# A change to a kernel

A Trainium2 kernel in raw Bass. Each change is traced through the code before it is run; then its result is given, and at the end why.

## The inputs

From the reference program:

~~~python
D_MODEL = 1024
BATCH = 1
SEQ = 256
DEPTH = 2
GRID_W = 64
CTX_LEN = 256
HEAD_DIM = 64
N_HEADS_A = 8
N_KV_A = 2
N_HEADS_B = 8
N_HEADS_C = 8
N_KV_C = 2
MIX_WIDTH = HEAD_DIM * (N_HEADS_A + N_HEADS_B + N_HEADS_C)
Q_BLOCK = 128
NB_ROWS = 8
NB_COLS = 16
WINDOW = 128
ROPE_THETA = 10000.0
EPS = 1e-6
IN_SIZES = (
    N_HEADS_A * HEAD_DIM, N_KV_A * HEAD_DIM, N_KV_A * HEAD_DIM,
    N_HEADS_B * HEAD_DIM, N_HEADS_B * HEAD_DIM, N_HEADS_B * HEAD_DIM,
    N_HEADS_C * HEAD_DIM, N_KV_C * HEAD_DIM, N_KV_C * HEAD_DIM,
    MIX_WIDTH,
)
IN_WIDTH = sum(IN_SIZES)
NSA_HEADS = 8
NSA_KV_GROUPS = 2
NSA_REP = NSA_HEADS // NSA_KV_GROUPS
CMP_LEN = 32
CMP_STRIDE = 16
CMP_HIDDEN = 128
SEL_BLOCK = 64
SEL_TOPK = 16
WINDOW_2 = 512
MOBA_HEADS = 8
MOBA_BLOCK = 256
MOBA_TOPK = 3
D_FF = 2816
NEG = -1e30
TINY = 1e-30
FORCE_BONUS = 1e4
NSA_WIDTH = NSA_HEADS * HEAD_DIM
NSA_KV_WIDTH = NSA_KV_GROUPS * HEAD_DIM
MOBA_WIDTH = MOBA_HEADS * HEAD_DIM
def setup_inputs(seed=0):
    out = dict(first_inputs(seed))
    for name, value in second_inputs(seed + 1).items():
        if name != "x":
            out[name + "_2"] = value
    return out
def setup_inputs(seed=0):
    import zlib
    import numpy as np
    out = dict(_drawn_inputs(seed))
    spreads = {}
    factors = {'q_norm_a': 8.0,
     'k_norm_a': 8.0,
     'rpb_b': 8.0,
     'sink_c': 8.0,
     'ffn1_norm_2': 8.0,
     'mix_norm_2': 8.0,
     'cmpk_pos_2': 8.0,
     'cmpv_pos_2': 12.953,
     'ffn2_norm_2': 8.0,
     'final_norm_2': 31.999}
    for name, (base, spread) in spreads.items():
        noise = np.random.default_rng([zlib.crc32(name.encode()), seed]).standard_normal(out[name].shape)
        drawn = base * np.exp(spread * noise) if base else spread * noise
        out[name] = __import__('jax').numpy.asarray(drawn.astype(out[name].dtype))
    for name, factor in factors.items():
        out[name] = (out[name] * factor).astype(out[name].dtype)
    return out
~~~

## The kernel

This version passes the check below. Parts that the changes do not touch are left out, as marked.

~~~python
from contextlib import ExitStack
from dataclasses import asdict, dataclass
import numpy as np
import concourse.bass as bass
from concourse import mybir
F32 = mybir.dt.float32
F32R = mybir.dt.float32r
ACT = mybir.ActivationFunctionType
ALU = mybir.AluOpType
AX = mybir.AxisListType
P = 128
D = 1024
KT = D // P
T = 256
TT = T // P
HD = 64
# ... lines 17 to 19 left out
GRID_W = 64
# ... lines 21 to 103 left out
def plan():
    one = {}
    at = dict.fromkeys(COUNTED, 0)
    for l in range(LAYERS):
        for s in block1_stages(l):
            s.at = dict(at)
            one[s.name, l] = s
# ... lines 111 to 123 left out
    return one, two, start, per_layer
# ... lines 125 to 153 left out
def qkv_places(mixer, j):
    if mixer == "B":
        return [((Q1, K1, V1)[j // 2], (j % 2) * PW, 0, PW)]
    return [(Q1, j * PW, 0, PW)] if j < 2 else [(K1, 0, 0, P), (V1, 0, P, P)]
def bcast(ap, axis, n):
    dims = [list(d) for d in ap.ap]
    return bass.AP(ap.tensor, ap.offset, dims[:axis] + [[0, n]] + dims[axis:])
ROPED2 = 2 * LAYERS
def turn_slots(m, nq):
    if m == "B":
        slots = [[("k", 0), ("k", 1), ("k", 2)], [("k", 3), ("q", 0), ("q", 1)], [("q", 2), ("q", 3)], []]
    elif m == "C":
        slots = [[("q", 2), ("q", 3)], [("k", 0), ("k", 1)], [("q", 0), ("q", 1)], []]
        slots = slots if nq == 4 else [slots[2], slots[1], [], []]
    else:
        slots = [[], [("q", 0), ("q", 1)], [("k", 0), ("k", 1), ("q", 2), ("q", 3)], []]
    return [[x for x in slot if x[0] == "k" or x[1] < nq] for slot in slots]
def late_gate(m, l):
    return 0 if (m, l) == ("A", 1) else 3 * l + "ABC".index(m) + 1 - l
ENTRY = LAYERS
RESTS = 3
DVE_START2, DVE_LAYER = 163, 73
POOL_ENTRY = 7
PANELS = START2["panels"] + LAYERS * PER_LAYER["panels"]
SPARE = 2
assert START2["panels"] % 2 == 0 and PER_LAYER["panels"] % 2 == 0
assert START2["steps"] % 2 == 0 and PER_LAYER["steps"] % 2 == 0
CONST = {}
_at = 0
for _name, _n in (("ones", P), ("sel", 2), ("eps", 1), ("ident", P),
                  ("cos1", TT * HD), ("sin1", TT * HALF), ("nsin1", TT * HALF),
                  ("cos2", TT * HALF), ("sin2", TT * HALF), ("nsin2", TT * HALF),
                  ("cosc", HALF), ("sinc", HALF), ("nsinc", HALF),
                  ("cmp_add", TT * NCMP), ("cmp_keep", TT * NCMP), ("head_of", NH), ("fold", 32), ("mask", 896)):
# ... lines 188 to 198 left out
Q1, K1, V1 = 0, 2048, 4096
Q2, KC2, KS2, VS2, M2 = 0, 1024, 1536, 2048, 2560
PT0 = 0
def program(nc, ctx, xin, smallg, small1, small2, consts, rpb, weights, out):
# ... lines 203 to 213 left out
    tok = sb("token_major", 3 * 2048)
# ... lines 215 to 241 left out
    psum = ctx.enter_context(nc.psum_tensor("bank", [P, 8 * 512], F32))
# ... lines 243 to 246 left out
    ident, ones, eps = const("ident"), const("ones"), const("eps")
# ... lines 248 to 275 left out
    scores, negmax, exped, normed = sem("scores"), sem("negmax"), sem("exped"), sem("probs_normed")
# ... lines 277 to 294 left out
    dve_chain, act_chain = sem("dve_chain"), sem("act_chain")
    stored = sem("stored")
    L = PER_LAYER
    grows = {
# ... lines 299 to 306 left out
        scores: (L["units"], 0), negmax: (L["units"], 0), exped: (L["units"], 0), normed: (L["units"], 0),
# ... lines 308 to 312 left out
        cm_pe: (5, 0), cm_act: (4, 0), cm_dve: (4, 0), cm_keys: (1, 0), dve_chain: (DVE_LAYER, 0),
# ... lines 314 to 323 left out
    class Chain:
        def __init__(self, s):
            self.s, self.n = s, 0
        def next(self):
            self.n += 1
            return now(self.s, self.n)
# ... lines 330 to 335 left out
    def compress_rows(j):
        return tok[:, 5632 + j * P:5632 + (j + 1) * P]
    def compress_weights(j, q):
        if j == 0:
            return tok[:, 3584 + q * P:3584 + (q + 1) * P]
        part, c = (bias, q * P) if q < 8 else (work, 2048 + (q - 8) * P) if q < 12 else (gates, 1280 + (q - 12) * P)
        return part[:, c:c + P]
    def compress_input(j, q):
        base = windows[:, j * 512 + q:j * 512 + q + 1]
        return bass.AP(base.tensor, base.offset, [list(base.ap[0]), [16, 32]])
    def step_banks(s):
        return banks[2 * (s % 2)], banks[2 * (s % 2) + 1]
    def first_panel(n):
        parts = ((raw[:, PAN:2 * PAN],), (gates[:, :],), (tok[:, PAN:2 * PAN],), (bias[:, :], tok[:, 4608:5632]))[n % 4]
# ... lines 350 to 358 left out
    def x_first(kt):
        return tok[:, kt % 4 * 512:(kt % 4 + 1) * 512]
    def head_squares(n, c):
        return tile4(gates[:, c * n:(c + 1) * n], 2)
    def x_normed(kt):
        return tok[:, kt * 512:(kt + 1) * 512]
# ... lines 365 to 377 left out
    def with_rest(hi):
        return bass.AP(hi.tensor, hi.offset, [list(hi.ap[0]), [NACT, 2], [1, T]])
# ... lines 380 to 387 left out
    gate_rows, windows = tok[:, 5632:6144], tok[:, M2:M2 + 1024]
# ... lines 389 to 393 left out
    class Unit:
        parts: list
        segs: list
        masks: list
        blocks: list
        bias: tuple = None
    @dataclass
    class Step:
        units: list
        copies: list
        adds: list
# ... lines 405 to 407 left out
        deferred: list
# ... lines 409 to 416 left out
    def attention_plan(blk, mixer, with_ctx):
        steps, pairs = [], []
        def val(tt, col):
            base = V1 + tt * 512 + col
            return tok[:, base:base + HD]
# ... lines 422 to 464 left out
        for p in range(NPAIR):
            g = p // 2
            for qt in range(TT):
# ... lines 468 to 475 left out
                for k in range(2):
                    for b in range(qt + 1):
                        for e in range(2):
                            v = VS2 + b * 256 + k * P + g * HD
                            adds.append((e, tok[:, v:v + HD], e * 512 + (2 * k + b) * P, P, qt * P, False))
# ... lines 481 to 483 left out
        for p in range(NPAIR):
# ... lines 485 to 491 left out
            for b in range(2):
                for e in range(2):
                    c = M2 + 1024 + (2 * p + e) * HD + b * 1536
                    adds.append((e, tok[:, c:c + HD], e * 512 + b * T + b * P, T - b * P, b * P, b == 0))
# ... lines 496 to 498 left out
    def merge_gate_place(r):
# ... lines 500 to 502 left out
        return tile4((gates[:, 0:512], gates[:, 512:1024], tok[:, M2 + 3072:M2 + 3584], tok[:, M2:M2 + 512])[j], 2)
    def head_part(j, wctx):
        return (Q1, j * PW, 4, 4 if wctx else 2) if j < 2 else (K1, 0, 2, 4)
# ... lines 506 to 512 left out
    def mask_at(c, kind):
        if kind == "near":
            return [(c, T, 0, 640)]
        if kind == "le":
            return [(c, P, HD, 256), (c + HD, HD, 2 * HD, 384)]
        return [(c, HD, HD, 448), (c, P, 2 * HD, 512)]
    def stat(u, field, n):
        a = (u % 8) * 8 + field
        return stats[:, a:a + n]
# ... lines 522 to 530 stand in the diff
        return banks[4 + b % 3]
    def probs(u):
        return work[:, (u % 4) * 512:(u % 4) * 512 + 512]
    def probsT(g):
        return tok[:, PT0 + (g % 2) * 1024:PT0 + (g % 2) * 1024 + 1024]
    def by_head(ap, c, n):
        return ap.rearrange("p (e q) -> p e q", e=2)[:, :, c:c + n]
    def gated(p):
        return work[:, 2048 + (p % 2) * T:2048 + (p % 2) * T + T]
# ... lines 540 to 564 left out
    def _(sp):
# ... lines 566 to 588 left out
        for layer in range(LAYERS):
            Place.layer = layer
            first = layer * L["panels"]
            for i, n in enumerate(RAWS):
# ... lines 593 to 597 left out
                if m == cmp0:
                    sp.dma_start(gates[:, 1792:1792 + KT * 32], weights[first + NSA_G][:, 0:KT * 32]).then_inc(gates_in, 16)
                    sp.dma_start(tok[:, 3584:3584 + PAN], weights[first + kv0 + 1]).then_inc(compress_in[0], 16)
                if n == TWO["nsa_q"].at["panels"]:
                    for q0, q1 in ((0, 8), (8, 12), (12, 16)):
                        to = compress_weights(1, q0)
                        to = bass.AP(to.tensor, to.offset, [list(to.ap[0]), [1, (q1 - q0) * P]])
                        sp.dma_start(to, weights[first + kv0 + 3][:, q0 * P:q1 * P]).then_inc(compress_in[1], 16)
# ... lines 606 to 611 left out
    def _(pool):
# ... lines 613 to 619 left out
        chain = Chain(pool_chain)
# ... lines 621 to 626 left out
        def add_a(k, j):
            pool.wait_ge(sqa_ready, now(sqa_ready, 4 * (k - 1) + j + 1))
            pool.tensor_tensor(squares_a(0), squares_a(0), squares_a(j), ALU.add).then_inc(pool_chain, 1)
            pool.wait_ge(pool_chain, chain.next())
        def halves_a():
            pool.tensor_tensor(squares_a(0)[:, 0:T], squares_a(0)[:, 0:T], squares_a(0)[:, T:2 * T], ALU.add).then_inc(acca_ready, 1)
        def add_b(k, j):
            pool.wait_ge(sqb_ready, 4 * (k - 1) + j + 1)
            pool.tensor_tensor(squares_b(0), squares_b(0), squares_b(j), ALU.add).then_inc(pool_chain, 1)
            pool.wait_ge(pool_chain, chain.next())
# ... lines 637 to 666 left out
        for kt in range(KT):
            pool.tensor_scalar(x_of(kt), x_of(kt), smg[:, kt:kt + 1], None, ALU.mult).then_inc(pool_chain, 1)
            pool.wait_ge(pool_chain, chain.next())
# ... lines 670 to 680 left out
    def _(act):
        chain = Chain(act_chain)
# ... lines 683 to 707 left out
        def modulate_first(k, n):
            st = ONE["ada", 0]
            def rows(j):
                begin(st.at["steps"] + j)
                r = ROWS0 + (j % 2) * PW
                act.activation(tok[:, r:r + PW], banks[5 + j % 2][:, 0:PW], ACT.Copy).then_inc(freed, 1)
            for t in range(KT // 2):
# ... lines 715 to 718 left out
                for kt in (2 * t, 2 * t + 1):
                    for part, normed in ((0, lat_normed), (1, ctx_normed)):
                        act.wait_ge(normed, kt + 1)
# ... lines 722 to 768 left out
        def attention(blk, mixer, with_ctx, st):
# ... lines 770 to 772 left out
            for i in range(len(steps) + 5):
# ... lines 774 to 785 left out
                if 0 <= j < len(steps):
# ... lines 787 to 790 left out
                    for c, n in steps[j].copies:
                        o = act.activation(by_head(probsT(g), c, n), by_head(prob_banks, c, n), ACT.Copy)
                    o.then_inc(probT_out, 1)
                if i < len(steps):
                    g = g0 + i
                    for e, un in enumerate(steps[i].units):
# ... lines 797 to 800 left out
                        for k, (c, w, sink, _) in enumerate(un.segs):
                            if sink is not None:
                                a = SMALL1["sink"][0] + st.layer * NSMALL1 + sink
                                act.activation(stat(u, 6 + k, 1), sm1[:, a:a + 1], ACT.Exp, bias=stat(u, k, 1))
                            x = act.activation(probs(u)[:, c:c + w], score_bank(u, st)[:, c:c + w], ACT.Exp,
                                               bias=stat(u, k, 1), accum_out=stat(u, 2 + k, 1))
# ... lines 807 to 831 left out
        for l in range(LAYERS):
# ... lines 833 to 845 left out
            for m in MIX1:
                def qkv(m):
                    st = ONE["qkv" + m, l]
                    s, tiles = st.at["steps"] - 1, st.at["tiles"]
                    for j in range(st.panels):
# ... lines 851 to 855 left out
                        if j - 1 in pairs_of(m):
                            sec = (Q1, K1, V1)[j // 2]
                            last = token_tiles(m, j - 1, wctx) - 1
                            act.wait_ge(freed, s)
                            for tt in range(last + 1):
                                act.wait_ge(*((tile_done, tiles + tt + 1) if tt < last else (tick, PANEL_TICK[n])))
                                e = act.activation(tok[:, sec + tt * 512:sec + (tt + 1) * 512], step_banks(s)[tt % 2][:, :], ACT.Copy)
# ... lines 863 to 963 left out
        for layer in range(LAYERS):
# ... lines 965 to 1015 left out
            q0, kv0, m0 = (TWO[x].at["panels"] for x in ("nsa_q", "nsa_kv", "moba_qkv"))
# ... lines 1017 to 1029 left out
            def tokens(name, c):
# ... lines 1031 to 1036 left out
                for tt in range(TT):
                    act.wait_ge(*((tick, now(tick, PANEL_TICK[n])) if tt else (tile_done, now(tile_done, st.at["tiles"] + c + 1))))
                    bank, scale = step_banks(s)[tt], rcol[:, tt:tt + 1]
                    if name == "nsa_q":
                        e = act.activation(tok[:, Q2 + tt * 512:Q2 + (tt + 1) * 512], bank[:, :], ACT.Identity, scale=scale)
                    elif name == "nsa_kv":
                        dst = tok[:, KS2:KS2 + 1024].rearrange("p (c t w) -> p c t w", c=2, t=2)[:, :, tt, :]
                        e = act.activation(dst.rearrange("p c (j w) -> p c j w", j=2),
                                           bank[:, :].rearrange("p (j c w) -> p c j w", j=2, c=2), ACT.Identity, scale=scale)
                    else:
                        a = M2 + tt * 1536 + c * 512
                        e = act.activation(tok[:, a:a + 512], bank[:, :], ACT.Identity, scale=scale)
# ... lines 1049 to 1053 left out
            def compress_gelu(j):
                act.wait_ge(folded, now(folded, j + 2))
                dst, src = glu[:, 0:32], step_banks(TWO["nsa_kv"].at["steps"] + 2 * j + 1)[1][:, 0:32]
                if j == 1:
                    dst = glu[:, 32:32 + P].rearrange("p (g r c) -> p g r c", g=2, r=4)
                    src = bcast(src.rearrange("p (g c) -> p g c", g=2), 2, 4)
# ... lines 1060 to 1146 left out
    def _(dve):
        chain = Chain(dve_chain)
# ... lines 1149 to 1162 left out
        def inverse(dst, k):
            dve.wait_ge(std_ready, now(std_ready, k))
            return dve.reciprocal(dst, dst)
        def second_norm(k):
            st = ONE["wout" + MIX1[-1], 0]
            n = st.at["panels"] + 3
            def normed(kt):
# ... lines 1170 to 1181 left out
            normed(0)
            normed(1)
            latents_lo(0)
            normed(2)
# ... lines 1186 to 1189 left out
            normed(4)
            latents_lo(3)
            normed(6)
# ... lines 1193 to 1222 left out
        def modulate_first(k, n):
# ... lines 1224 to 1232 left out
            for part in range(2):
                inverse(inv[part], part + 1).then_inc(dve_chain, 1)
                dve.wait_ge(dve_chain, chain.next())
            dve.wait_ge(small1_in, 16)
            for t in range(KT // 2):
                pair_modulation(t)
                for kt in (2 * t, 2 * t + 1):
                    for part, normed in ((0, lat_normed), (1, ctx_normed)):
                        a = kt * 2 + part
                        dve.scalar_tensor_tensor(x_first(kt)[:, part * T:(part + 1) * T], x_of(kt, part * T, (part + 1) * T),
                                                 moda[:, a:a + 1], inv[part], ALU.mult, ALU.mult).then_inc(normed, 1)
# ... lines 1244 to 1254 left out
        def pair_modulation(t):
# ... lines 1256 to 1259 left out
            dve.tensor_tensor(m, cols, bcast(add, 3, 2), ALU.add).then_inc(dve_chain, 1)
            dve.wait_ge(dve_chain, chain.next())
            weight = sm1[:, SMALL1["norm_w"][0] + 2 * t:SMALL1["norm_w"][0] + 2 * t + 2]
            dve.scalar_tensor_tensor(moda[:, 4 * t:4 * t + 4].rearrange("p (t c) -> p t c", c=2),
                                     mod[:, 16 + 4 * t:20 + 4 * t].rearrange("p (t c) -> p t c", c=2), 1.0, bcast(weight, 2, 2),
                                     ALU.add, ALU.mult).then_inc(pair_ready, 1)
            dve.wait_ge(pair_ready, t + 1)
        def modulation(l, a, b, cols, k):
# ... lines 1268 to 1270 left out
            o = dve.tensor_tensor(m, cols.rearrange("p (t c) -> p t c", c=2), bcast(add[:, a:b], 2, 2), ALU.add)
# ... lines 1272 to 1276 left out
            dve.wait_ge(dve_chain, chain.next())
            dve.scalar_tensor_tensor(moda[:, l * 16:(l + 1) * 16].rearrange("p (t c) -> p t c", c=2), m[:, 8:16, :], 1.0,
                                     bcast(weight, 2, 2), ALU.add, ALU.mult).then_inc(mod_ready, 1)
# ... lines 1280 to 1283 left out
        def attention(blk, mixer, with_ctx, st):
# ... lines 1285 to 1287 left out
            for i in range(len(steps) + 6):
                j = i - 4
                if 0 <= j < len(steps) and steps[j].last:
# ... lines 1291 to 1295 left out
                    if late and pairs[pr][0] == NPAIR - 1:
                        dve.wait_ge(gate_last_out, late)
                        m = dve.scalar_tensor_tensor(y, out_bank[:, 0:T], 0.5, gate_of(1, pairs[pr]), ALU.mult, ALU.mult)
                    elif blk == 1:
                        m = dve.tensor_tensor(y, out_bank[:, 0:T], gate_of(1, pairs[pr]), ALU.mult)
                    else:
                        m = dve.tensor_copy(y, out_bank[:, 0:T])
                    if steps[j].deferred:
                        m.then_inc(dve_chain, 1)
                        dve.wait_ge(dve_chain, chain.next())
                        m = dve.tensor_tensor(y, out_bank[:, T:2 * T], y, ALU.mult)
                    m.then_inc(omul, 1)
                j = i - 1
                if 0 <= j < len(steps) and not steps[j].deferred:
                    for e, un in enumerate(steps[j].units):
                        u = 2 * (g0 + j) + e
                        ns = len(un.segs)
                        dve.wait_ge(exped, now(exped, u + 1))
                        inv = stat(u, 4, ns)
                        dve.reciprocal(inv, stat(u, 2, ns)).then_inc(dve_chain, 1)
                        dve.wait_ge(dve_chain, chain.next())
                        qt, col = un.segs[0][3]
                        dve.tensor_tensor(inv, inv, gT[:, qt * 24 + col:qt * 24 + col + 2], ALU.mult).then_inc(dve_chain, 1)
                        dve.wait_ge(dve_chain, chain.next())
                        for k, (c, w, _, _) in enumerate(un.segs):
                            m = dve.tensor_scalar(probs(u)[:, c:c + w], probs(u)[:, c:c + w], inv[:, k:k + 1], None, ALU.mult)
                        m.then_inc(normed, 1)
                for r, slot in enumerate(GATE_SLOTS if blk == 2 else ()):
                    n = st.at["panels"] + r
                    if i == slot + 1:
# ... lines 1326 to 1328 left out
                        dve.tensor_tensor(merge_gate_place(r), tile4(banks[7][:, :], 2), bcast(rs[:, :], 1, 2),
                                          ALU.mult).then_inc(merge_scaled, 1)
                for e in range(2 if i < len(steps) else 0):
                    un, u = steps[i].units[e], 2 * (g0 + i) + e
                    dve.wait_ge(scores, now(scores, u + 1))
                    bank = score_bank(u, st)
                    if un.bias is not None:
# ... lines 1336 to 1338 left out
                        dve.tensor_tensor(bank[:, 0:T], bank[:, 0:T], mk, ALU.add).then_inc(bias_used, 1)
                        dve.wait_ge(bias_used, 2 * nb + un.bias[1] + 1)
                    ns = len(un.segs)
                    nm = stat(u, 0, ns)
                    w = un.segs[0][1]
                    if ns == 2 and un.segs[1][1] != w:
                        for k, (c, wk, _, _) in enumerate(un.segs):
                            m = dve.reduce_max(nm[:, k:k + 1], bank[:, c:c + wk], AX.X, negate=True)
                    else:
                        src = bank[:, 0:w] if ns == 1 else tile4(bank, 2)[:, :, 0:w]
                        m = dve.reduce_max(nm, src, AX.X, negate=True)
                    if un.segs[0][2] is not None:
                        m.then_inc(dve_chain, 1)
                        dve.wait_ge(dve_chain, chain.next())
                        a = SMALL1["sink"][0] + st.layer * NSMALL1 + un.segs[0][2]
                        one = sm1[:, a:a + 1]
                        sinks = bass.AP(one.tensor, one.offset, [list(one.ap[0]), [0, ns]])
# ... lines 1356 to 1361 left out
                    w = 2 * T if with_ctx else T
                    g = gates[:, 1536:1536 + w]
                    dve.scalar_tensor_tensor(g, g, 1.0, banks[6][:, 0:w], ALU.add, ALU.mult).then_inc(gate_last_out, 1)
                j = i - 1
                if 0 <= j < len(steps) and steps[j].deferred:
                    g, un = g0 + j, steps[j].units[0]
                    ns = len(un.segs)
                    dve.wait_ge(exped, now(exped, 2 * g + 2))
                    if un.segs[0][2] is not None:
                        dve.tensor_tensor(stat2(g, 2, ns), stat2(g, 2, ns), stat2(g, 6, ns), ALU.add).then_inc(dve_chain, 1)
                        dve.wait_ge(dve_chain, chain.next())
                    dve.reciprocal(stat2(g, 4, ns), stat2(g, 2, ns)).then_inc(normed, 2)
                j = i - 5
                if 0 <= j < len(steps) and steps[j].last:
                    pr = steps[j].pair
                    dve.wait_ge(uhi, now(uhi, p0 + pr + 1))
                    dve.tensor_tensor(u_of(alo, blk, pairs[pr]), gated(p0 + pr), u_of(ahi, blk, pairs[pr]).bitcast(F32),
                                      ALU.subtract).then_inc(usplit, 1)
                if blk == 1 and 3 <= i < 5:
                    split_half(ONE["gate" + mixer, st.layer].at["panels"] + 3, i - 3)
                if blk == 2 and i < 2:
                    split_half(st.at["panels"] + 1, i)
                for r, slot in enumerate(ADA_SLOTS[mixer] if st.panels and blk == 1 else ()):
# ... lines 1385 to 1398 left out
        def entry_scale():
            t = invb
            inverse(inva, 5).then_inc(dve_chain, 1)
            dve.wait_ge(dve_chain, chain.next())
            dve.wait_ge(sumb_done, ENTRY)
            dve.tensor_tensor(t, banks[6][:, 0:T], inva, ALU.mult).then_inc(dve_chain, 1)
            dve.wait_ge(dve_chain, chain.next())
            dve.tensor_tensor(t, t, inva, ALU.mult).then_inc(both_scaled, 1)
            inverse(t, 6).then_inc(dve_chain, 1)
            dve.wait_ge(dve_chain, chain.next())
            dve.tensor_tensor(rs[:, :], t, inva, ALU.mult).then_inc(rs_ready, 1)
        def rope(src, dst, heads, cos, sin, nsin, rows=P, dup=False):
# ... lines 1411 to 1413 left out
            b1 = bcast(bcast(cos, 1, 2), 1, heads)
            dve.tensor_tensor(t1, x, b1, ALU.mult)
            dve.tensor_tensor(t2[:, :, 0, :], x[:, :, 1, :], bcast(nsin, 1, heads), ALU.mult)
            dve.tensor_tensor(t2[:, :, 1, :], x[:, :, 0, :], bcast(sin, 1, heads), ALU.mult).then_inc(dve_chain, 1)
            dve.wait_ge(dve_chain, chain.next())
            a, b = work[0:rows, 0:heads * HD], work[0:rows, 512:512 + heads * HD]
            if not dup:
                dve.tensor_tensor(dst, a, b, ALU.add).then_inc(dve_chain, 1)
                dve.wait_ge(dve_chain, chain.next())
            else:
# ... lines 1424 to 1426 left out
                dve.wait_ge(dve_chain, chain.next())
                dve.tensor_tensor(d[:, :, 1, :], a, b, ALU.add).then_inc(dve_chain, 1)
                dve.wait_ge(dve_chain, chain.next())
        dve.memset(csil[:, :], 0.0).then_inc(c_zero, 1)
        for l in range(LAYERS):
# ... lines 1432 to 1444 left out
            def heads_of(j):
                sec, col, heads, tiles = head_part(j, wctx)
                return tok[:, sec:sec + 2048].rearrange("p (t w) -> p t w", t=4)[:, 0:tiles, col:col + heads * HD]
            def head_norm(j, split=None):
# ... lines 1449 to 1453 left out
                if wctx:
                    dve.tensor_tensor(sq.rearrange("p (t w) -> p t w", t=tiles), x, x, ALU.mult).then_inc(dve_chain, 1)
                    dve.wait_ge(dve_chain, chain.next())
# ... lines 1457 to 1462 left out
                dve.reciprocal(h, h).then_inc(dve_chain, 1)
                dve.wait_ge(dve_chain, chain.next())
                x4 = x.rearrange("p t (h f) -> p t h f", h=heads)
                dve.tensor_tensor(x4, x4, bcast(tile4(h, tiles), 3, HD), ALU.mult).then_inc(dve_chain, 1)
                dve.wait_ge(dve_chain, chain.next())
                w = small("qn" if j < 2 else "kn")
                dve.tensor_tensor(x4, x4, bcast(bcast(w, 1, heads), 1, tiles), ALU.mult).then_inc(dve_chain, 1)
                dve.wait_ge(dve_chain, chain.next())
                if split is not None and wctx:
                    split_half(split, 1)
            def rope_tiles(src, col, heads, dup=False):
                x = tok[:, src:src + 1024].rearrange("p (t w) -> p t w", t=2)[:, :, col:col + heads * HD]
# ... lines 1475 to 1479 left out
                dve.tensor_tensor(*whole, bcast(cos, 2, heads), ALU.mult)
                dve.tensor_tensor(t2[:, :, :, 0, :], x[:, :, :, 1, :], bcast(nsin, 2, heads), ALU.mult)
                dve.tensor_tensor(t2[:, :, :, 1, :], x[:, :, :, 0, :], bcast(sin, 2, heads), ALU.mult).then_inc(dve_chain, 1)
                dve.wait_ge(dve_chain, chain.next())
                a, b = (work[:, y:y + n].rearrange("p (t h f) -> p t h f", t=TT, h=heads) for y in (0, 512))
                if not dup:
                    y = tok[:, src:src + 1024].rearrange("p (t w) -> p t w", t=2)[:, :, col:col + heads * HD]
                    dve.tensor_tensor(y, a.rearrange("p t h f -> p t (h f)"), b.rearrange("p t h f -> p t (h f)"),
                                      ALU.add).then_inc(dve_chain, 1)
                    dve.wait_ge(dve_chain, chain.next())
                    return
                d = work[:, 1024:1024 + 2 * n].rearrange("p (t h e f) -> p t h e f", t=TT, h=heads, e=2)
                for e in range(2):
                    dve.tensor_tensor(d[:, :, :, e, :], a, b, ALU.add).then_inc(dve_chain, 1)
                    dve.wait_ge(dve_chain, chain.next())
            def rotate(j):
                if j == 2:
                    rope_tiles(K1, 0, 2, dup=True)
                elif j is not None:
                    rope_tiles(Q1, j * PW, 4)
                for tt in range(4 if j == 2 else 2 if j is None else 0):
                    tabs = [const(x)[:, tt * w:tt * w + HALF] for x, w in (("cos1", HD), ("sin1", HALF), ("nsin1", HALF))] if tt < 2 else None
                    if j is None:
                        q = tok[:, Q1 + tt * 512:Q1 + (tt + 1) * 512]
                        rope(q, q, 8, *tabs)
                        continue
                    k = tok[:, K1 + tt * 512:K1 + tt * 512 + P]
                    kd = work[:, 1024 + tt * 256:1024 + (tt + 1) * 256]
                    if tt >= 2:
                        dve.tensor_copy(kd.rearrange("p (h e f) -> p h e f", h=2, e=2),
                                        bcast(k.rearrange("p (h f) -> p h f", h=2), 2, 2)).then_inc(dve_chain, 1)
                        dve.wait_ge(dve_chain, chain.next())
# ... lines 1512 to 1604 left out
        assert chain.n == DVE_START2, chain.n
        for layer in range(LAYERS):
            Place.layer = layer
            chain.n = DVE_START2
# ... lines 1609 to 1613 left out
            def up(st, first_hidden, scales):
                n0, s0 = st.at["panels"], st.at["steps"]
                with dve.Fori(0, FT // 2) as turn:
                    Place.turn = turn
                    for j in range(2):
# ... lines 1619 to 1624 left out
                        dve.tensor_tensor(tile4(gu, 2), tile4(gu, 2), bcast(rs[:, :], 1, 2), ALU.mult).then_inc(scaled, 1)
# ... lines 1626 to 1633 left out
            def residual(s, j, factor, rests):
# ... lines 1635 to 1640 left out
                dve.wait_ge(dve_chain, chain.next())
# ... lines 1642 to 1672 left out
            def rotate(tt, what):
                tabs = [const(x)[:, tt * HALF:(tt + 1) * HALF] for x in ("cos2", "sin2", "nsin2")]
                if what == "nsa_q":
                    q = tok[:, Q2 + tt * 512:Q2 + (tt + 1) * 512]
                    rope(q, q, 8, *tabs)
                elif what == "nsa_k":
                    rope(tok[:, KS2 + tt * 256:KS2 + (tt + 1) * 256], work[:, 1024 + tt * 512:1024 + (tt + 1) * 512], 4,
                         *tabs, dup=True)
                else:
                    a = M2 + tt * 1536 + what * 512
                    rope(tok[:, a:a + 512], tok[:, a:a + 512], 8, *tabs)
            st = TWO["cmp_kv"]
            q0, kv0, m0 = (TWO[x].at["panels"] for x in ("nsa_q", "nsa_kv", "moba_qkv"))
            sq0, skv0, s0 = (TWO[x].at["steps"] for x in ("nsa_q", "nsa_kv", "moba_qkv"))
            split_panel(q0)
            dve.wait_ge(freed, now(freed, st.at["steps"] + 1))
            for tt in range(TT):
                kd = work[:, 1024 + tt * 512:1024 + (tt + 1) * 512].rearrange("p (k e f) -> p k e f", k=4, e=2)
                k = tok[:, KC2 + tt * 256:KC2 + (tt + 1) * 256].rearrange("p (k f) -> p k f", k=4)
                dve.tensor_copy(kd, bcast(k, 2, 2))
            x2 = gates[:, 0:4 * 272].rearrange("p (k t) -> p k t", k=4)
            dve.memset(x2[:, :, T - 1:272], 0.0).then_inc(roped, 1)
            split_panel(q0 + 1)
# ... lines 1696 to 1698 left out
            for kg in range(4):
                base = gates[:, kg * 272:kg * 272 + 256]
                src = bass.AP(base.tensor, base.offset, [base.ap[0], [16, NCMP], [2, 16]])
                o = dve.tensor_tensor(windows[:, kg * 256:(kg + 1) * 256].rearrange("p (n j) -> p n j", n=NCMP), src,
                                      bcast(pos[:, (kg // 2) * 16:(kg // 2 + 1) * 16], 1, NCMP), ALU.add)
# ... lines 1704 to 1733 left out
            dve.tensor_tensor(cmpw[:, :].rearrange("p (q h c) -> p q h c", q=2, h=NH),
                              banks[7][:, 0:256].rearrange("p (q h c) -> p q h c", q=2, h=NH),
                              bcast(tile4(const("cmp_add"), 2), 2, NH), ALU.add).then_inc(dve_chain, 1)
            dve.wait_ge(dve_chain, chain.next())
            heads = cmpw[:, :].rearrange("p (a c) -> p a c", c=NCMP)
            dve.reduce_max(cstat[:, 0:16], heads, AX.X, negate=True).then_inc(dve_chain, 1)
            dve.wait_ge(dve_chain, chain.next())
            dve.tensor_tensor(heads, heads, bcast(cstat[:, 0:16], 2, NCMP), ALU.add).then_inc(cm_dve, 1)
# ... lines 1742 to 1748 left out
            keep = bcast(tile4(const("cmp_keep"), 2), 2, NH)
            w4 = cmpw[:, :].rearrange("p (q h c) -> p q h c", q=2, h=NH)
            dve.tensor_tensor(w4, w4, keep, ALU.mult).then_inc(dve_chain, 1)
            dve.wait_ge(dve_chain, chain.next())
            dve.reduce_sum(cstat[:, 0:16], heads, AX.X).then_inc(dve_chain, 1)
            dve.wait_ge(dve_chain, chain.next())
            dve.tensor_scalar(cstat[:, 0:16], cstat[:, 0:16], TINY, None, ALU.max).then_inc(dve_chain, 1)
            dve.wait_ge(dve_chain, chain.next())
            dve.reciprocal(cstat[:, 0:16], cstat[:, 0:16]).then_inc(dve_chain, 1)
            dve.wait_ge(dve_chain, chain.next())
            g0 = tile4(gT[:, :], 2).rearrange("p q (h b) -> p q h b", b=3)[:, :, :, 0]
            dve.tensor_tensor(tile4(cstat[:, 0:16], 2), tile4(cstat[:, 0:16], 2), g0, ALU.mult).then_inc(dve_chain, 1)
            dve.wait_ge(dve_chain, chain.next())
            dve.wait_ge(cm_pe, now(cm_pe, 4))
            dve.tensor_tensor(vblk.rearrange("p (h f) -> p h f", h=NH), bcast(banks[7][:, 256:256 + HD], 1, NH),
                              bcast(const("head_of"), 2, HD), ALU.mult)
            dve.tensor_tensor(heads, heads, bcast(cstat[:, 0:16], 2, NCMP), ALU.mult).then_inc(cm_dve, 1)
# ... lines 1766 to 1803 left out
            assert chain.n == DVE_START2 + DVE_LAYER, chain.n
# ... lines 1805 to 1807 left out
        for j in range(3):
            dve.tensor_tensor(x_pair(j), x_pair(j), bcast(banks[5][:, 0:T], 1, 2), ALU.mult).then_inc(x_done, 1)
# ... lines 1810 to 1813 left out
    def _(pe):
        Place.layer = Place.turn = None
        def mm3(dst, whi_, wlo_, xhi_, xlo_, start, stop):
            pe.matmul(dst, whi_, xhi_, start=start, stop=False, skip_group_check=True)
            pe.matmul(dst, whi_, xlo_, start=False, stop=False, skip_group_check=True)
            return pe.matmul(dst, wlo_, xhi_, start=False, stop=stop, skip_group_check=True)
        def mm2(bank, whi_, wlo_, xhi_, start, stop):
            pe.matmul(bank.rearrange("p (c t) -> p c t", c=2), whi_, with_rest(xhi_), start=start, stop=False, skip_group_check=True)
            return pe.matmul(bank[:, 0:T], wlo_, xhi_, start=False, stop=stop, skip_group_check=True)
# ... lines 1823 to 1829 left out
        def feature_major(n, dst, m, rhs, blocks=range(NB), inputs=None, begins=True, ends=True):
            bl = list(blocks)
# ... lines 1832 to 1843 left out
        def feature_major_rest(n, bank, m, rhs, inputs=None, blocks=range(NB)):
            for b in blocks:
# ... lines 1846 to 1849 left out
                o = mm2(bank, wh, wl, rhs(b), b == 0, b == NB - 1)
            return o
        def token_major(n, dst, blk, tt, width=PW, inputs=None, tiles=range(KT), fresh=True):
# ... lines 1853 to 1860 left out
        def token_quarter(n, half, quarter, bank, tt, blk):
            need(n, quarter)
            for a in (2 * quarter, 2 * quarter + 1):
                kt = 4 * half + a
                xh, xl = (act_x(x, blk, kt, tt * P, (tt + 1) * P) for x in (ahi, alo))
                o = mm3(bank[:, :], xh, xl, slot_hi(n, a * 512, a * 512 + 512), slot_lo(n, a * 512, a * 512 + 512),
                        kt == 0, kt == KT - 1)
            return o
        def token_half(n, half, banks_of, blk, s, done=()):
            for quarter in range(2):
                for tt, bank in enumerate(banks_of):
# ... lines 1872 to 1875 left out
                    o = token_quarter(n, half, quarter, bank, tt, blk)
# ... lines 1877 to 1879 left out
        def ada_panel(n, bank):
# ... lines 1881 to 1883 left out
            for a in range(2):
                for g in range(4):
                    kt = 4 * a + g
                    o = pe.matmul(bank[32 * g:32 * g + 32, 0:PW], csil[:, kt * 32:(kt + 1) * 32],
                                  parts[kt // per][:, kt % per * PW:(kt % per + 1) * PW],
                                  start=a == 0, stop=a == 1, skip_group_check=True)
            o.then_inc(tick, 1)
        def warming(n, bank=banks[5], source=work[:, 2048:2560]):
            for _ in range(n):
                pe.matmul(bank[:, 0:T], ones, source[:, 0:T], start=True, stop=True, skip_group_check=True)
        def to_columns(rows, dst):
            for e in range(2):
                o = pe.matmul(dst[:, 2 * e:2 * e + 2], rows[:, e * P:(e + 1) * P], const("sel"),
                              start=True, stop=True, skip_group_check=True)
            return o
        def norm_added(k):
            pe.wait_ge(acca_ready, now(acca_ready, k))
            pe.matmul(banks[7][:, 0:T], ones, squares_a(0)[:, 0:T], start=True, stop=False, skip_group_check=True)
        def norm_last(k):
            pe.wait_ge(sqa_ready, now(sqa_ready, 4 * k))
            pe.matmul(banks[7][:, 0:T], ones, squares_a(3)[:, 0:T], start=False, stop=False, skip_group_check=True)
            pe.matmul(banks[7][:, 0:T], ones, squares_a(3)[:, T:2 * T], start=False, stop=True, skip_group_check=True).then_inc(suma_done, 1)
        def token_sums(bank, squares, ready, steps, done=None):
            for q in steps:
                pe.wait_ge(*((ready[0], 1) if q == 0 else (ready[1], q + 1)))
                for e in range(2 if q else 1):
                    for tt in range(TT):
                        o = pe.matmul(bank[:, 2 * tt:2 * tt + 2], squares(q)[:, e * T + tt * P:e * T + (tt + 1) * P], ones[:, 0:2],
                                      start=q + e + tt == 0, stop=q == 3 and e == 1, skip_group_check=True)
            if done is not None:
                o.then_inc(done, 1)
        def over_rows_of_tokens(bank, part):
            pe.wait_ge(inv_cols, part + 1)
# ... lines 1917 to 1923 stand in the diff
            norm_last(k)
            pe.wait_ge(accb_ready, k)
            pe.matmul(banks[6][:, 0:T], ones, squares_b(0)[:, 0:T], start=True, stop=False, skip_group_check=True)
            pe.wait_ge(sqb_ready, 4 * k)
            pe.matmul(banks[6][:, 0:T], ones, squares_b(3)[:, 0:T], start=False, stop=False, skip_group_check=True)
            pe.matmul(banks[6][:, 0:T], ones, squares_b(3)[:, T:2 * T], start=False, stop=True, skip_group_check=True).then_inc(sumb_done, 1)
        def turn(b, blocks):
            if b - 2 >= 1:
                pe.wait_ge(turn_out, now(turn_out, b - 2))
            for k, src in enumerate(blocks):
                o = pe.transpose(turn_bank(b)[:, k * P:(k + 1) * P], src, ident)
            o.then_inc(turned, 1)
        def attention(blk, mixer, with_ctx, st, ahead):
# ... lines 1937 to 1939 left out
            for i in range(len(steps) + 3):
                if i < len(steps):
# ... lines 1942 to 1948 left out
                    for k in range(len(units[0].parts)):
                        for a, b in ((0, 0), (0, 1), (1, 0)):
                            for e in range(2):
                                q, keys, c, w = units[e].parts[k]
                                o = pe.matmul(score_bank(2 * g + e, st)[:, c:c + w], q[a], keys[b], start=k + a + b == 0, stop=a == 1,
                                              skip_group_check=True)
                                if a == 1 and k == len(units[0].parts) - 1 and not masks:
                                    o.then_inc(scores, 1)
                    for k, (c, n, pick, rows) in enumerate(masks):
                        for e in range(2):
                            o = pe.matmul(score_bank(2 * g + e, st)[:, c:c + n], rounded(e, pick, P), rounded(e, rows, n),
                                          start=False, stop=True, skip_group_check=True)
# ... lines 1961 to 1967 left out
                if 0 <= j < len(steps):
# ... lines 1969 to 1971 left out
                    for e, un in enumerate(steps[j].units):
                        if steps[j].deferred:
                            pe.wait_ge(exped, now(exped, 2 * g + e + 1))
                        else:
                            pe.wait_ge(normed, now(normed, 2 * g + e + 1))
                        for c, d in un.blocks:
                            o = pe.transpose(prob_banks[:, e * 512 + d:e * 512 + d + P], probs(2 * g + e)[:, c:c + P], ident)
                    o.then_inc(probT, 1)
                j = i - 3
                if blk == 2 and i == len(steps) + 2:
                    ahead(2)
                if 0 <= j < len(steps):
                    g, step = g0 + j, steps[j]
                    if late and j == 0:
                        pe.wait_ge(gate_last_out, late)
                    if step.first and p0 + step.pair >= 1:
                        pe.wait_ge(omul, now(omul, p0 + step.pair))
# ... lines 1989 to 1997 stand in the diff
                        pe.matmul(out_bank[:, 0:T], vblk[:, pr * P:(pr + 1) * P], pcT, start=True, stop=False,
                                  skip_group_check=True)
                    for k, (e, v, c, n, q0, start) in enumerate(step.adds):
                        o = pe.matmul(out_bank[e * HD:(e + 1) * HD, q0:q0 + n], v, probsT(g)[:, c:c + n],
                                      start=start, stop=k >= len(step.adds) - 2, skip_group_check=True)
                    o.then_inc(pv, 1)
                for r, slot in enumerate(GATE_SLOTS if blk == 2 else ()):
                    if i == slot and i < len(steps) + 2:
# ... lines 2006 to 2032 left out
        for l in range(LAYERS):
# ... lines 2034 to 2046 left out
            if wctx:
# ... lines 2048 to 2052 left out
                for t in range(KT // 2):
# ... lines 2054 to 2060 left out
                    for j in (2 * t, 2 * t + 1):
                        pe.wait_ge(freed, st.at["steps"] + j + 1)
                        r, c = ROWS0 + (j % 2) * PW, 4 * (t + 4 * (j % 2))
                        o = to_columns(tok[:, r:r + PW], banks[4][:, c:c + 4])
# ... lines 2065 to 2120 left out
            def turn_tile(m, kind, tt, b):
                if kind == "q" or m == "B":
                    a = (Q1 if kind == "q" else K1) + tt * 512
                    turn(b, [tok[:, a + i * P:a + (i + 1) * P] for i in range(4)])
# ... lines 2125 to 2248 left out
        for layer in range(LAYERS):
# ... lines 2250 to 2309 left out
            for tt in range(TT):
                o = pe.matmul(banks[7][:, T + 2 * tt:T + 2 * tt + 2], rs[:, tt * P:(tt + 1) * P], ident[:, 0:2],
                              start=True, stop=True, skip_group_check=True)
# ... lines 2313 to 2316 left out
            for a in range(2):
                for g in range(4):
                    kt = 4 * a + g
                    o = pe.matmul(step_banks(s)[0][32 * g:32 * g + 32, :].rearrange("p (c t) -> p c t", c=2),
                                  gates[:, 1792 + kt * 32:1792 + (kt + 1) * 32], with_rest(act_x(ahi, 2, kt, 0, T)).bitcast(F32),
                                  start=a == 0, stop=a == 1, skip_group_check=True)
            o.then_inc(tick, 1)
            def compress(j):
# ... lines 2325 to 2327 left out
                for a in range(4):
                    for g in range(4):
                        q = 4 * a + g
                        o = pe.matmul(step_banks(s)[0][32 * g:32 * g + 32, 0:P], compress_input(j, q), compress_weights(j, q),
                                      start=a == 0, stop=a == 3, skip_group_check=True)
                o.then_inc(tick, 1)
            def compress_fold(j):
# ... lines 2335 to 2337 left out
                pe.matmul(step_banks(s)[1][:, 0:32], compress_rows(j), const("fold"), start=True, stop=True,
                          skip_group_check=True).then_inc(folded, 1)
# ... lines 2340 to 2377 left out
            pe.transpose(banks[7][:, 0:P], kct[:, P:2 * P], ident).then_inc(cm_pe, 1)
# ... lines 2379 to 2390 left out
            pe.matmul(banks[7][:, 256:256 + HD], glu[:, 32:32 + P], small("w2v"), start=True, stop=True,
                      skip_group_check=True).then_inc(cm_pe, 1)
# ... lines 2393 to 2544 left out
def constants():
# ... lines 2546 to 2553 left out
    col = q % GRID_W
# ... lines 2555 to 2572 left out
    end = np.arange(NCMP) * 16 + 31
# ... lines 2574 to 2588 left out
def bias_tiles(rpb):
    t = np.arange(T)
    row, col = t // GRID_W, t % GRID_W
# ... lines 2592 to 2630 left out
~~~

## The check

Each version is built for the chip and then run in the instruction-level simulator with its race detector on. The run must end, and the outputs must be finite and agree with the reference within bounds. A version can fail by a data race, a semaphore race, a deadlock, NaN or inf, wrong values, a read of memory that it has not written, or a refusal by the build. The simulator fills memory that was never written with NaN and refuses most reads of bytes that still belong to an earlier tile.

## Change 1, to the kernel above

~~~diff
--- before.py
+++ after.py
@@ -522,9 +522,9 @@
     def stat2(g, field, n):
         one = stat(2 * g, field, 1)
         return bass.AP(one.tensor, one.offset, [list(one.ap[0]), [8, 2], [1, n]])
-    def over_rows(u, field):
-        one = stat(u, field, 1)
-        return bass.AP(one.tensor, one.offset, [list(one.ap[0]), [0, HD]])
+    def over_head_rows(g, field):
+        one = stat(2 * g, field, 1)
+        return bass.AP(one.tensor, one.offset, [list(one.ap[0]), [8, 2], [0, HD]])
     prob_banks = psum[:, 4 * 512:6 * 512]
     out_bank = banks[6]
     def turn_bank(b):
@@ -1917,7 +1917,7 @@
             for tt in range(TT):
                 one = cstat[:, 4 * part + 2 * tt:4 * part + 2 * tt + 1]
                 col = bass.AP(one.tensor, one.offset, [list(one.ap[0]), [0, P]])
-                o = pe.matmul(bank[:, tt * P:(tt + 1) * P], col, ident, start=True, stop=True, skip_group_check=True)
+                o = pe.transpose(bank[:, tt * P:(tt + 1) * P], col, ident)
             o.then_inc(scale_rows, 1)
         def norm_both(k):
             norm_added(k)
@@ -1989,9 +1989,7 @@
                     if step.deferred:
                         pe.wait_ge(normed, now(normed, 2 * g + 2))
                     for k, q0 in step.deferred:
-                        for e in range(2):
-                            pe.matmul(out_bank[e * HD:(e + 1) * HD, T + q0:T + q0 + P], over_rows(2 * g + e, 4 + k), ident,
-                                      start=True, stop=True, skip_group_check=True)
+                        pe.transpose(out_bank[:, T + q0:T + q0 + P], over_head_rows(g, 4 + k), ident)
                     pe.wait_ge(probT_out, now(probT_out, g + 1))
                     if step.cmp:
                         pr = pairs[step.pair][0]
~~~

### Trace

1. The hunks, in order.
 - Helpers: `over_rows(u, field)` (one head, step 0 over HD) goes. `over_head_rows(g, field)` comes, with dims partition, `[8, 2]`, `[0, HD]` over `stats`.
 - `over_rows_of_tokens`: `pe.matmul(..., col, ident, start=True, stop=True)` becomes `pe.transpose(..., col, ident)` into `bank[:, tt * P:(tt + 1) * P]`. `scale_rows` still follows.
 - PE attention, deferred part: two 64-row matmuls per `(k, q0)` into `out_bank` (bank 6), columns T+q0 to T+q0+P, become one 128-row transpose.

2. Address of `over_head_rows`. `stat(u, field, n)` starts at `(u % 8) * 8 + field`. For g=0, field 4, the offsets are 4 and 12, which are units 0 and 1. For g=1 they are 20 and 28, units 2 and 3. For g=3 they are 52 and 60, units 6 and 7. At g=4, 2g % 8 is 0 and the offsets are 4 and 12 again. Does the step of 8 ever leave the ring of 64? 2g % 8 is at most 6, so the odd unit is at most 7; with k=1 the last offset is 61. The read stays inside, and `stat2` uses the same `[8, 2]` step.

3. Values. The old pair gave, for e and i below 64, `out[e*64+i, q] = stat(2g+e, 4+k)[q]`, because the stationary column repeats and `ident` picks row q. The new stationary has 128 columns, index e*64+i, each holding `stat(2g+e, 4+k)`. `in.T @ identity` is the same array: partitions 0 to 63 for e=0, 64 to 127 for e=1. DVE then multiplies `out_bank[:, T:2 * T]` by `y`, rows in that layout. The values agree.

4. Operands. Is a transpose with a repeated source legal? `col` with step 0 was already the stationary operand in the matmul. Both forms keep dim 0 as the 128 partitions and later dims as element steps, which is how the Trainium skill's SBUF page describes an operand. The new pattern has two free dims totalling 128 elements. A transpose writes its input dtype uncast, per the PSUM page; `psum` is F32, and the statistics feed fp32 reciprocal and scale work. Declarations of `stats` and `cstat` are left out, so their dtype is not confirmed in print. `turn` already transposes with the same `ident` into these F32 banks.

5. Bits of bank 6. The old writes had `start=True` on partitions 0-63 and 64-127, clearing all four quadrants of the bank, then setting bits at T+q0. Could a transpose harm sums in columns 0:T? The transposes come before `step.adds` of the same step on the PE, whose matmuls start and complete in program order. The moba adds have start `b == 0` for each e; b=0 covers columns 0 to 255, and b=1 accumulates onto 128 to 255. Clearing beforehand is harmless, and the adds do not address columns from T on. If a pair has several steps, the old code cleared at the same point on the same quadrants, so stored data of a finished query block is untouched either way.

6. Ordering. Who writes the statistics before the read? `dve.reciprocal(stat2(g, 4, ns), stat2(g, 2, ns)).then_inc(normed, 2)`; the PE waits `now(normed, 2 * g + 2)` before the loop, so both units are ready. For g=0 the wait is 2, for g=1 it is 4. The transpose reads both units at once, and that wait covers both. Bank 6 reuse: `step.first` waits on `omul` for earlier pairs, above this block. Completion: `o.then_inc(pv, 1)` sits on the last add, later in PE order, so DVE reads after the transposes. No wait was removed.

7. `over_rows_of_tokens`. Two transposes fill columns 0-127 and 128-255. The second may clear bits of the first but not data, and nothing accumulates there. `o` is the second transpose, so `scale_rows` still counts one completion after both; `inv_cols` still guards the read of `cstat`.

8. Dropping `skip_group_check`. Could the group check object? Transposes in `turn` and into `prob_banks` run without that flag, up to four to a bank. In bank 6 the last two adds of each step carry stop, one per half where e alternates. Some starts and adds are left out.

9. Name check: no printed line still calls `over_rows(`; `over_rows_of_tokens` is a separate function.

10. Weighing: the riskiest access is the 3-D stationary into one 128-row transpose in bank 6. Step 3 gives equal values, and `pe.wait_ge(normed, now(normed, 2 * g + 2))` closes its ordering. What remains is a builder refusal of shape or dtype, for which no printed line speaks. The forecast is a pass.

Verdict before the run: it passes the check (chance of passing: 80 in 100).

### Result

The version was refused by the build.

~~~text
AssertionError: matmul: the stationary operand (lhsT) lowers to [[64, 128], [8, 2], [0, 64]], which must be a [K, M] pattern with exactly one free dimension (got 3 dims including the partition dim); slice or rearrange lhsT so its free dims merge (the compiler back end: "RHS AP can only have one free dimension")
  line 2626, in kernel: program(nc, ctx, t["xin"], t["smallg"], t["small1"], t["small2"], t["consts"], t["rpb"], t["weights"], out)
  line 1813, in program: @block.tensor
  line 2237, in _: attention(1, m, wctx, ONE["attn" + m, l], lambda k: qkv_ahead("B", k))
  line 1992, in attention: pe.transpose(out_bank[:, T + q0:T + q0 + P], over_head_rows(g, 4 + k), ident)
~~~

## Trying a fix

The message refuses the stationary operand of the transpose at line 1992, reached from `attention(1, m, wctx, ...)`. It lowers to `[[64, 128], [8, 2], [0, 64]]`: the partition pair with the row step of 64, then `[8, 2]` for the two heads and `[0, HD]` for the repeats. Both free dims come from the changed helper `over_head_rows`. They cannot merge, because one step would have to stay at 0 for 64 elements and then jump by 8. `M` must be a single free dim. The old `over_rows` had only `[0, HD]`. A repair must give each stationary operand one free dim and still fill partitions 0 to 127. One 64-row transpose per head does so without moving or copying `stats`. The other changed operand, `col` with `[0, P]`, already has one free dim.

~~~diff
--- before.py
+++ after.py
@@ -523,7 +523,7 @@
         one = stat(2 * g, field, 1)
         return bass.AP(one.tensor, one.offset, [list(one.ap[0]), [8, 2], [1, n]])
-    def over_head_rows(g, field):
-        one = stat(2 * g, field, 1)
-        return bass.AP(one.tensor, one.offset, [list(one.ap[0]), [8, 2], [0, HD]])
+    def over_rows(u, field):
+        one = stat(u, field, 1)
+        return bass.AP(one.tensor, one.offset, [list(one.ap[0]), [0, HD]])
     prob_banks = psum[:, 4 * 512:6 * 512]
     out_bank = banks[6]
@@ -1990,5 +1990,6 @@
                         pe.wait_ge(normed, now(normed, 2 * g + 2))
                     for k, q0 in step.deferred:
-                        pe.transpose(out_bank[:, T + q0:T + q0 + P], over_head_rows(g, 4 + k), ident)
+                        for e in range(2):
+                            pe.transpose(out_bank[e * HD:(e + 1) * HD, T + q0:T + q0 + P], over_rows(2 * g + e, 4 + k), ident)
                     pe.wait_ge(probT_out, now(probT_out, g + 1))
                     if step.cmp:
~~~

Each stationary operand is now 128 partitions by one free dim of 64 with step 0, and the outputs on partitions 0 to 63 and 64 to 127 match the original matmuls. The wait on `normed` for `2 * g + 2` covers both heads, and no semaphore count changes. The remaining risks are a builder rule on transposes to 64 rows, and a hidden fault in the `col` transpose. A pass is likelier than not. Chance of passing: 82 in 100.

The patched version was refused by the build.

~~~text
DOES NOT COMPILE: (Matmult: I-7432)Source Kernel "kernel:"File "kernel.py",line 1993 [INTERNAL_ERROR] [NCC_IBIR151] PSUM partition on transpose matrix multiplication outputs must be 0, got partition 64 instead!
[cut]
~~~

### A second try, on top of the first

The first refusal is gone: one free dim per stationary operand was the right cure for it, but the patch fell short by putting a transpose where none may write. The message, which is cut, names line 1993 and NCC_IBIR151: a transpose's PSUM output must start at partition 0, and it got 64. In the first try `e == 1` gives `out_bank[e * HD:(e + 1) * HD, ...]`, so rows 64 to 127. The original matmuls could start there. The change's turn to transposes brought the rule in. A repair has to start both outputs at partition 0 and keep one free dim each. Head 1 can be transposed over all 128 rows, and head 0 then over rows 0 to 63, which leaves 64 to 127 to head 1.

~~~diff
--- before.py
+++ after.py
@@ -523,7 +523,7 @@
         one = stat(2 * g, field, 1)
         return bass.AP(one.tensor, one.offset, [list(one.ap[0]), [8, 2], [1, n]])
-    def over_rows(u, field):
+    def over_rows(u, field, n):
         one = stat(u, field, 1)
-        return bass.AP(one.tensor, one.offset, [list(one.ap[0]), [0, HD]])
+        return bass.AP(one.tensor, one.offset, [list(one.ap[0]), [0, n]])
     prob_banks = psum[:, 4 * 512:6 * 512]
     out_bank = banks[6]
@@ -1990,6 +1990,7 @@
                         pe.wait_ge(normed, now(normed, 2 * g + 2))
                     for k, q0 in step.deferred:
-                        for e in range(2):
-                            pe.transpose(out_bank[e * HD:(e + 1) * HD, T + q0:T + q0 + P], over_rows(2 * g + e, 4 + k), ident)
+                        for e in (1, 0):
+                            n = (e + 1) * HD
+                            pe.transpose(out_bank[0:n, T + q0:T + q0 + P], over_rows(2 * g + e, 4 + k, n), ident)
                     pe.wait_ge(probT_out, now(probT_out, g + 1))
                     if step.cmp:
~~~

Both outputs start at partition 0 and both operands have a single free dim, of 128 and then 64. PE writes land in issue order, so head 0 ends on rows 0 to 63 and head 1 on 64 to 127, before the adds and their `pv`. The double write of rows 0 to 63 is the new risk, if a transpose were to add instead of overwrite. Banks reused by `turn` speak against that. No semaphore count changes, so a pass is likely. Chance of passing: 80 in 100.

The patched version passed the check.

The run confirms that both transposes build and that their order in the PE queue gives the right values in the simulator; the patched version was not run on a chip. The patch cures the fault for the check. The second try said that a repair has to start both outputs at partition 0; that holds only while both stay transposes, since the build had accepted a plain `pe.matmul` to rows 64 to 127 before the change. The patch gives up the single 128-row transpose for both heads: each `(k, q0)` again takes two instructions, and rows 0 to 63 are written twice. `over_rows_of_tokens` passed in the same run, and no run tested it alone.

## Why change 1 failed

The build refused change 1 by one rule: a stationary operand must lower to one free dim. It refused the first try by a second rule: a transpose's PSUM output must start at partition 0. Both come from its messages. Before the change, `over_rows` supplied the single dim `[0, HD]`. The second head was written to rows 64 to 127 by a plain `pe.matmul`, which the build accepted at that start partition.

On a chip. The build refuses this version, so no program exists and nothing reaches a chip.

The trace in hindsight. Step 4 went wrong. It wrote "The new pattern has two free dims totalling 128 elements" and still let the operand through, because dim 0 was the partitions and `col` already had step 0. Neither fact bears on how many free dims a stationary operand may have.

The printed code gave the hint. Removed `over_rows` and kept `col` each have one free dim, and the old code issued one matmul per head with `for e in range(2)`. The `[NACT, 2], [1, T]` pattern of `with_rest` appears in the printed matmuls only as the moving operand, and the printed stationary `compress_input`, `[16, 32]`, has one. Testing 8 against 0 × 64 would have shown that the dims cannot merge.

Step 10 named a refusal over shape as the remaining risk, then dismissed it because "no printed line speaks" for it. The address, value and ordering steps do not bear on the refusal.

The second rule did not touch the version that the trace judged, whose output began at partition 0. It met only the first try, which kept the transpose and moved it to the upper half. The printed transposes in `turn` and into `prob_banks` take all partitions of their bank, so they gave no example of a start at 64. The patched version keeps both outputs at partition 0 and lets head 0 overwrite rows 0 to 63.

To carry over. When a change hands a matmul or transpose a new hand-built stationary pattern, check that its free dims merge into one [step, count] pair. A pattern of that rank seen on a moving or DVE operand does not show that it is legal as lhsT. When a matmul becomes a transpose, check also that its PSUM output starts at partition 0.
